# A change to a kernel

A Trainium2 kernel in raw Bass. Each change is traced through the code before it is run; then its result is given, and at the end why.

## The inputs

From the reference program:

~~~python
D_MODEL = 1024
BATCH = 1
SEQ = 512
DEPTH = 2
DEC_BATCH = 8
DEC_SEQ = 8
PAST_LEN = 1024
PAGE_SIZE = 128
N_A = DEPTH // 2
N_B = DEPTH - N_A
DN_HEADS = 6
DN_DK = 128
DN_DV = 128
DN_CONV = 4
DN_CHUNK = 64
DN_QKV = DN_HEADS * (2 * DN_DK + DN_DV)
DN_WIDTH = DN_HEADS * DN_DV
SB_HEADS = 12
SB_DH = 64
SB_WIDTH = SB_HEADS * SB_DH
SB_BIAS_INIT = -9.0
Q_BLOCK = 128
N_MEM = 256
MEM_HEADS = 4
MEM_DH = 64
MEM_WIDTH = MEM_HEADS * MEM_DH
D_FF = 2816
FFN_CONV = 3
EPS = 1e-6
A_DN_COLS = DN_QKV + DN_WIDTH + 2 * DN_HEADS
A_IN_COLS = A_DN_COLS + MEM_WIDTH
A_MIX = DN_WIDTH + MEM_WIDTH
B_IN_COLS = SB_WIDTH + MEM_WIDTH
B_MIX = SB_WIDTH + MEM_WIDTH
kernel_name = "yoco_deltanet_stickbreaking_decoder_step"
~~~

The reference program's inputs, by name, type and shape:

~~~text
x_prompt: float32 [1, 512, 1024]
x_sample: float32 [8, 8, 1024]
mem_prompt: float32 [1, 256, 1024]
cache_k: float32 [80, 128, 12, 64]
cache_v: float32 [80, 128, 12, 64]
page_table: int32 [8, 8]
cache_mem_k: float32 [2, 8, 256, 4, 64]
cache_mem_v: float32 [2, 8, 256, 4, 64]
state_dn: float32 [1, 8, 6, 128, 128]
state_dn_conv: float32 [1, 8, 3, 2304]
state_ffn_conv: float32 [2, 8, 2, 5632]
norm_mix_pre: float32 [2, 1024]
norm_mix_post: float32 [2, 1024]
norm_ffn_pre: float32 [2, 1024]
norm_ffn_post: float32 [2, 1024]
w_in_a: float32 [1, 1024, 3340]
w_out_a: float32 [1, 1024, 1024]
dn_conv_w: float32 [1, 4, 2304]
dn_a_log: float32 [1, 6]
dn_dt_bias: float32 [1, 6]
dn_o_gain: float32 [1, 128]
kv_norm: float32 [1024]
w_kv: float32 [1024, 1536]
w_in_b: float32 [1, 1024, 1024]
w_out_b: float32 [1, 1024, 1024]
sb_bias: float32 [1, 12]
mem_norm: float32 [2, 1024]
w_mem_kv: float32 [2, 1024, 512]
ffn_w_up: float32 [2, 1024, 5632]
ffn_conv_w: float32 [2, 3, 5632]
ffn_conv_b: float32 [2, 5632]
ffn_w_down: float32 [2, 2816, 1024]
~~~

## The kernel

This version passes the check below. Parts that the changes do not touch are left out, as marked.

~~~python
from contextlib import ExitStack
import numpy as np
import concourse.bass as bass
from concourse import mybir
from concourse.alu_op_type import AluOpType as ALU
ACT = mybir.ActivationFunctionType
F32 = mybir.dt.float32
F32R = mybir.dt.float32r
I32 = mybir.dt.int32
AX_X = mybir.AxisListType.X
P = 128
D_MODEL = 1024
KD = D_MODEL // P
SEQ = 512
DEC_B, DEC_T = 8, 8
NS = DEC_B * DEC_T
NT = SEQ + NS
HALF = NT // 2
DN_H = 6
QKV = 3 * DN_H
DN_TAPS, FF_TAPS = 4, 3
FF = 2816 // P
SB_H, DH = 12, 64
SBC = SB_H * DH // P
MEMC = 2
N_MEM = 256
PAGES = 8
NC = PAGES + 1
QC = 2 * DEC_T
ZW = PAGES * P + NS
SLOT = KD * P
# ... lines 32 to 35 left out
NCH = SEQ // P
KVR = SBC * NT + NCH * SBC * P + SBC * P
ARENA = (QKV + DN_H + 2 * KD) * NT + KVR
CH = ARENA // NT
LEVELS = 7
LEVELS_S = 3
class Steps:
    def __init__(self, sem, names):
        self.sem, self.names, self.n, self.next = sem, names, len(names), 0
    def mark(self, name):
        assert self.names[self.next % self.n] == name, (name, self.names[self.next % self.n])
        self.next += 1
# ... lines 48 to 53 stand in the diff
    f = lambda m: m.astype(np.float32)
    neg = lambda m: np.where(m, 0.0, NEG).astype(np.float32)
    levels = [f((s >> (l + 1) == t >> (l + 1)) & (((t >> l) & 1) == 1) & (((s >> l) & 1) == 0))
              for l in range(LEVELS)]
    common = np.concatenate([np.ones((P, P), np.float32), f(s == t)], 1)
    dn = np.concatenate(levels + [f(s <= t), neg(s <= t), f(same8 & (s <= t)), neg(same8 & (s <= t)), f(same8)], 1)
    b, col = np.arange(DEC_B)[None, :, None], np.arange(NS)[None, None, :]
    new = neg((col // DEC_T == b) & (col % DEC_T < s[:, :, None] % DEC_T)).reshape(P, -1)
    sb = np.concatenate([f(s >= t), neg(s < t), np.zeros((P, SEQ - P), np.float32), new], 1)
    return common, dn, sb
UNIT_PLAN = [("mem0", 4), ("mem1", 4), ("in_a", QKV + DN_H + MEMC), ("out_a", KD), ("up0", 2 * FF), ("down0", 3 * KD),
             ("v", SBC), ("k", SBC), ("in_b", SBC + MEMC), ("out_b", KD), ("up1", 2 * FF), ("down1", 3 * KD)]
UNITS = dict(UNIT_PLAN)
# ... lines 67 to 82 left out
def build(nc, d):
    with ExitStack() as ctx:
# ... lines 85 to 88 left out
        PB = ctx.enter_context(nc.psum_tensor("PB", [P, 8, 512], F32))
        hT = sb("hT", P, KD, NT)
        at = nc.sbuf_base
        arena = sb("arena", P, ARENA)
        BIG, MIX, XN = (QKV + DN_H), (QKV + DN_H) + KD, (QKV + DN_H) + 2 * KD
        big = arena[:, 0:BIG * NT]
        allv = arena[:, 0:CH * NT].rearrange("p (c n) -> p c n", n=NT)
        mixT, xnT = allv[:, BIG:MIX, :], allv[:, MIX:XN, :]
# ... lines 97 to 99 left out
        membuf = sb("membuf", P, 4 * SLOT)
# ... lines 101 to 116 left out
        sbias = sb("sbias", P, 2)
        biash = sb("biash", P, SB_H)
        pages = sb("pages", 1, DEC_B * PAGES, dt=I32)
        ones, ident = common[:, 0:P], common[:, P:2 * P]
# ... lines 121 to 124 left out
        strict8 = pconst[:, P + SEQ:P + SEQ + DEC_B * NS]
# ... lines 126 to 140 left out
        onec = small[:, 32:33]
# ... lines 142 to 148 left out
        kvT = kvr[:, 0:SBC * NT].rearrange("p (c n) -> p c n", c=SBC)
        o = SBC * NT
        vtok = kvr[:, o:o + NCH * SBC * P].rearrange("p (t n) -> p t n", t=NCH)
# ... lines 152 to 165 left out
        kv_stored, mkv_stored, queries = sem("kv_stored"), sem("mkv_stored"), sem("queries")
# ... lines 167 to 169 left out
        def store(eng, out, src):
            eng.dma_start(out, src).then_inc(stored, 16)
# ... lines 172 to 185 left out
        xflat = xnT[:, :, :].rearrange("p c n -> p (c n)")
# ... lines 187 to 208 left out
        def steps(prefix, table):
            return {e: Steps(sem(f"{prefix}_{e}"), names.split()) for e, names in table.items()}
# ... lines 211 to 263 left out
        def act_stats(act, name, src, n=NT, after=None):
            j = stat[name] - 1
            for k in range(KD):
                if j * KD + k >= 2:
                    act.wait_ge(sq_summed, j * KD + k - 1)
                if after:
                    act.wait_ge(hid, HID[after] - KD + k + 1)
                nc.scalar.activation(sq[:, k % 2, 0:n], src[:, k, 0:n], ACT.Square).then_inc(sq_ready, 1)
            act.wait_ge(sq_summed, (j + 1) * KD)
            before = {"mem": 0, "mix_pre0": applied["mem1"], "mix_post1": applied["mix_pre1"]}
# ... lines 274 to 281 left out
        def dve_apply(dve, stat_name, name, src, dst, n=NT):
# ... lines 283 to 290 left out
        def dve_residual(dve, name):
            src = downv if name.startswith("ffn") else outv
# ... lines 293 to 334 left out
        def pe_split(pe, name):
            u0, s0 = UNIT0[name], SPLIT0[name]
# ... lines 337 to 343 left out
        def pe_down(pe, name):
            u0, s0 = UNIT0[name], SPLIT0[name]
# ... lines 346 to 357 left out
        def pe_plain(pe, name, x, n=NT, swap=False, count=2, first=0):
            u0 = UNIT0[name] + first
            def unit(i, k):
# ... lines 361 to 367 left out
                else:
                    for t in range(-(-n // P)):
                        m = min(P, n - t * P)
                        dst = PB[0:m, k, t * P:(t + 1) * P] if t < 4 else PB[0:m, 2 + k, 0:P]
# ... lines 372 to 382 left out
        def act_evac(act, name, place, count, first=0, scale=1.0, func=ACT.Copy, split=True, split_end=True):
            u0 = UNIT0[name] + first
            def turn(i, ahead):
                for k in range(2):
                    act.wait_ge(unit_done, 2 * i + (u0 + k + 1))
                    for dst, src in place(i, k):
                        last = nc.scalar.activation(dst, src, func, scale=scale)
                    last.then_inc(evacuated, 1)
                    if ahead:
                        act_hi(act, name, i, k, first + 2)
# ... lines 393 to 400 left out
        def row(a, c, lo=0, hi=NT):
            if isinstance(c, int):
                return a[:, c, lo:hi]
            return a[:, bass.ds(c, 1), lo:hi].rearrange("p a n -> p (a n)")
# ... lines 405 to 407 left out
        def act_down(act, name):
            u0 = UNIT0[name]
            def turn(i, end):
                for m in range(2):
                    for third in range(3):
                        w = 3 * m + third
                        act.wait_ge(unit_done, 6 * i + (u0 + w + 1))
                        if third == 2:
                            for b in range(2):
                                last = nc.scalar.activation(row(downv, 2 * i + m, b * HALF, (b + 1) * HALF),
                                                            PB[:, 2 * b + m, 0:HALF], ACT.Copy)
                            last.then_inc(evacuated, 3)
                        if not (end and w >= 4):
                            act_hi(act, name, 3 * i, w % 2, w // 2 * 2 + 2)
# ... lines 422 to 427 left out
        def act_conv(act, name, taps, units):
            pad, u0, cb = taps - 1, UNIT0[name], conv_base[name]
            with act.Fori(0, units // 2) as i:
                for k in range(2):
# ... lines 432 to 443 left out
                    elif k == 0:
                        act.wait_ge(conv_done, 2 * i + (cb + k + 3))
                        act.wait_ge(y_ready, i + (cb // 2 + 1))
                        nc.scalar.activation(gate, acc[:, k, :], ACT.Gelu_apprx_tanh,
                                             bias=scalar_of(ffw[:, int(name[-1]), :, :], 2 * i, FF_TAPS)).then_inc(gated, 1)
                    else:
                        act.sem_inc(gated, 1)
        def dve_conv(dve, name, taps, units):
            cb, u0 = conv_base[name], UNIT0[name]
            wts = dnw if name == "in_a" else ffw[:, int(name[-1]), :, :]
            base = dv.value
# ... lines 455 to 486 left out
        def pool_conv(pool, name, taps, units):
            pad, cb, u0 = taps - 1, conv_base[name], UNIT0[name]
            st = cstate[:, 0:units * DEC_B * pad].rearrange("p (c b n) -> p c b n", c=units, b=DEC_B)
# ... lines 490 to 590 left out
        def dn_pe(pe, s, c, before, levels, T, sample):
# ... lines 592 to 668 left out
            if not sample:
                for g in G:
                    wait("act", f"wt{g}")
                    for h in range(3 * g, 3 * g + 3):
                        dst = bank(2 + g)[:, h - 3 * g, :]
# ... lines 674 to 677 left out
                for g in G:
                    wait("act", f"vn{g}")
                    for h in range(3 * g, 3 * g + 3):
                        dst = bank(4 + g)[:, h - 3 * g, :]
# ... lines 682 to 690 left out
            else:
                wait("pool", "qd")
                wait("dve", "vb1")
                for h in range(DN_H):
# ... lines 695 to 699 left out
                    dst = PB[0:T, 2 + h % 2, 0:P]
# ... lines 701 to 705 left out
                    dst = bank(4 + h // 3, P, T)[:, h % 3, :]
# ... lines 707 to 775 left out
        def dn_dve(dve, s, c, before, levels, T, sample, cols, out):
# ... lines 777 to 814 left out
            for l in range(1, levels):
                for g in G:
                    if l < levels - 1:
# ... lines 818 to 820 left out
                        nc.vector.tensor_tensor(heads(Tm, g, T, T), heads(Tm, g, T, T), bank(2 + g, T, T),
                                                ALU.subtract).then_inc(S_, mark(f"x{l}_{g}"))
                    wait("pe", f"xt{l}_{g}")
                    wait("dve", f"tt0{g}" if l == 1 else f"xt{l - 1}_{g}")
                    nc.vector.tensor_tensor(heads(TT, g, T, T), heads(TT, g, T, T), bank(4 + g, T, T),
                                            ALU.subtract).then_inc(S_, mark(f"xt{l}_{g}"))
            if not sample:
                for h in range(DN_H):
                    g = h // 3
                    wait("pe", f"s{g}")
                    nc.vector.scalar_tensor_tensor(out=Sst[:, h, :], in0=Sst[:, h, :], scalar=eg[:, h, T - 1:T],
                                                   in1=bank(6 + g)[:, h % 3, :], op0=ALU.mult, op1=ALU.add).then_inc(S_, mark(f"s{h}"))
            else:
                for h in range(DN_H):
# ... lines 835 to 846 left out
                    nc.vector.tensor_tensor(S8[h % 2].rearrange("p b n -> p (b n)"), S8[h % 2].rearrange("p b n -> p (b n)"),
                                            PB[:, 6:8, :].rearrange("p a n -> p (a n)"), ALU.add).then_inc(S_, mark(f"sn{h}"))
# ... lines 849 to 887 left out
        def dn_run(eng, e, fn, extra):
            eng.sem_inc(dn_p[e].sem, dn_p[e].n)
            eng.sem_inc(dn_s[e].sem, dn_s[e].n)
# ... lines 891 to 904 left out
        def pe_mem(pe, layer):
# ... lines 906 to 908 left out
            pe.sem_inc(s["pe"].sem, s["pe"].n)
            with pe.Fori(0, NCH) as t:
                pe.wait_ge(s["pool"].sem, s["pool"].at("st", t))
# ... lines 912 to 935 left out
            pe.sem_inc(s["pe"].sem, s["pe"].n)
            pe.wait_ge(s["pool"].sem, s["pool"].at("qz"))
            for g in G:
                pe.wait_ge(sp_["act"].sem, sp_["act"].at("o", NCH - 1))
# ... lines 940 to 960 left out
        def act_mem(act, layer):
            s, ss_ = ma[layer]
            act.sem_inc(s["act"].sem, s["act"].n)
            with act.Fori(0, NCH) as t:
                act.wait_ge(s["dve"].sem, s["dve"].at("mx", t))
                act.wait_ge(s["pe"].sem, s["pe"].at("tr", t - 1))
                for h in range(4):
                    nc.scalar.activation(prob[:, h, :], PB[:, h // 2, (h % 2) * N_MEM:(h % 2 + 1) * N_MEM], ACT.Exp,
                                         bias=vmax[:, h:h + 1], accum_out=vsum[:, h:h + 1]).then_inc(
# ... lines 970 to 972 left out
                nc.scalar.activation(probT[:, :, :], PB[:, 2:4, :].rearrange("p a (x t) -> p (a x) t", t=P),
                                     ACT.Copy).then_inc(s["act"].sem, s["act"].mark("tc"))
                act.wait_ge(s["pe"].sem, s["pe"].at("av", t))
                nc.scalar.activation(mixT[:, 6:8, bass.ds(t * P, P)], PB[:, 6, 0:2 * P].rearrange("p (f t) -> p f t", f=2),
                                     ACT.Copy).then_inc(s["act"].sem, s["act"].mark("o"))
            s = ss_
            act.sem_inc(s["act"].sem, s["act"].n)
            for g in G:
# ... lines 981 to 983 left out
                nc.scalar.activation(prob[:, 0, :], PB[:, 0, 0:N_MEM], ACT.Exp, bias=vmax[:, 0:1],
                                     accum_out=vsum[:, 0:1]).then_inc(s["act"].sem, s["act"].mark("e0"))
                act.wait_ge(s["pe"].sem, s["pe"].at("tr", g))
                nc.scalar.activation(probT[:, 0:2, :], PB[:, 2, 0:2 * P].rearrange("p (x t) -> p x t", x=2),
                                     ACT.Copy).then_inc(s["act"].sem, s["act"].mark("tc"))
                act.wait_ge(s["pe"].sem, s["pe"].at("av", g))
                for e in range(2):
                    for f in range(MEMC):
                        last = nc.scalar.activation(
                            mixT[64 * e:64 * e + 64, 6 + f, SEQ + 32 * g:SEQ + 32 * g + 32].rearrange("p (b t) -> p b t", b=4),
                            PB[64 * e:64 * e + 64, 6, f * 64:(f + 1) * 64].rearrange("p (b x) -> p b x", b=4)[:, :, 8 * e:8 * e + 8],
                            ACT.Copy)
                    last.then_inc(s["act"].sem, s["act"].mark(f"o{e}"))
        def dve_mem(dve, layer):
            s, ss_ = ma[layer]
            dve.sem_inc(s["dve"].sem, s["dve"].n)
            with dve.Fori(0, NCH) as t:
# ... lines 1001 to 1010 left out
            dve.sem_inc(s["dve"].sem, s["dve"].n)
            for g in G:
# ... lines 1013 to 1015 left out
                dve.wait_ge(s["act"].sem, s["act"].at("e0", g))
# ... lines 1017 to 1020 left out
        def pool_mem(pool, layer):
            s, ss_ = ma[layer]
            pool.sem_inc(ss_["pool"].sem, ss_["pool"].n)
            for h in range(4):
                e = h % 2
                last = nc.gpsimd.tensor_copy(qmblk[64 * e:64 * e + 64, h // 2, :, 8 * h:8 * h + 8],
                                             mq[64 * e:64 * e + 64, h // 2, SEQ:NT].rearrange("p (b t) -> p b t", b=DEC_B))
            last.then_inc(ss_["pool"].sem, ss_["pool"].mark("qz"))
            pool.wait_ge(ss_["pool"].sem, ss_["pool"].at("qz"))
            pool.sem_inc(s["pool"].sem, s["pool"].n)
            with pool.Fori(0, NCH) as t:
# ... lines 1032 to 1039 stand in the diff
        sP = [sbs[:, 2560:3840], membuf[:, 0:1280]]
# ... lines 1041 to 1080 stand in the diff
            with act.Fori(0, SBC) as i:
                for e in range(2):
                    act.wait_ge(s["dve"].sem, s["dve"].at(f"m{e}", i))
                    nc.scalar.activation(sP[e], sP[e], ACT.Exp).then_inc(s["act"].sem, s["act"].mark(f"e{e}"))
                    act.wait_ge(s["act"].sem, s["act"].at(f"e{e}", i))
                    nc.scalar.activation(sP[e], sP[e], ACT.Ln, bias=onec).then_inc(s["act"].sem, s["act"].mark(f"l{e}"))
                for e in range(2):
                    act.wait_ge(s["dve"].sem, s["dve"].at(f"d{e}", i))
                    nc.scalar.activation(zP[e], zP[e], ACT.Exp).then_inc(s["act"].sem, s["act"].mark(f"w{e}"))
                act.wait_ge(s["pe"].sem, s["pe"].at("v1", i))
                nc.scalar.activation(mixT[:, bass.ds(i, 1), 0:SEQ].rearrange("p a n -> p (a n)"), PB[:, 6, :],
                                     ACT.Copy).then_inc(s["act"].sem, s["act"].mark("o"))
        def dve_sbp(dve):
            s = spr
# ... lines 1095 to 1172 stand in the diff
                for w, (f0, f1) in enumerate(SETS):
                    for c in range(NC):
                        for f in range(f0, f1):
                            g, n = f - f0, P if c < PAGES else NS
                            v = vpage[:, c, f * P:(f + 1) * P] if c < PAGES else vnew64[0:NS, f * P:(f + 1) * P]
# ... lines 1178 to 1266 stand in the diff
            return lambda i, k: [(mkv[:, layer, 1, :, k * P:(k + 1) * P], PB[:, k, 0:N_MEM].rearrange("p (t n) -> p t n", t=2))]
        def v_place(i, k):
            col = bass.ds((2 * i + k) * P, P)
            return [(vtok[:, :, col], PB[:, k, :].rearrange("p (t n) -> p t n", t=NCH)),
                    (vnew64[0:NS, col], PB[0:NS, 2 + k, 0:P])]
        @block.tensor
        def _(pe):
            mn = [bigv[:, 0:KD, :], bigv[:, KD:2 * KD, :]]
            pe.wait_ge(mem_loaded, MEM_LOADS)
            pe_stats(pe, "mem", N_MEM)
# ... lines 1277 to 1288 left out
            for layer in range(2):
                if layer:
                    pe_stats(pe, "kv")
                    pe.wait_ge(normed, applied["kv"])
                    pe_plain(pe, "v", PLACE["k"][0], swap=True, count=SBC)
# ... lines 1294 to 1306 left out
        def _(act):
            act.sem_inc(gated, 2)
# ... lines 1309 to 1337 left out
            for layer in range(2):
                if layer:
# ... lines 1340 to 1351 left out
                    act.wait_ge(ssm["act"].sem, ssm["act"].at("m", DEC_B - 1))
# ... lines 1353 to 1372 left out
        def _(dve):
            dve.sem_inc(conv_done, 2)
            dve.sem_inc(y_ready, 1)
# ... lines 1376 to 1404 left out
        def _(pool):
# ... lines 1406 to 1408 left out
            nc.gpsimd.memset(onec, 1.0).then_inc(zeroed, 1)
            nc.gpsimd.memset(rawp[:, :, 0:DN_TAPS - 1], 0.0).then_inc(pads_zeroed, 1)
            pool.sem_inc(tail_kept, 2)
# ... lines 1412 to 1437 left out
            for layer in range(2):
                if layer:
                    pool.dma_start(pconst[:, 0:P + SEQ + DEC_B * NS], d["c_sb"]).then_inc(consts_b, 16)
# ... lines 1441 to 1475 left out
        def _(sp):
            def load(s, dst, src):
                sp.dma_start(dst, src).then_inc(s, 16)
# ... lines 1479 to 1484 left out
            def feed(name, first=0, count=None):
                n = UNITS[name] if count is None else count
                def pair(i, first):
                    u0, s0 = UNIT0[name] + first, SPLIT0[name] + first
                    own = first > 0 or not isinstance(i, int)
                    for k in range(2):
                        if (name if own else AFTER.get(name)) in PLAIN:
                            sp.wait_ge(unit_done, 2 * i + (u0 + k - 1))
                        elif u0:
                            sp.wait_ge(lo_ready, 2 * i + (s0 + k - 1))
                        r = 2 * i + (u0 + k)
                        src = d["w8"][r] if isinstance(r, int) else d["w8"][bass.ds(r, 1), :, :].rearrange("a p n -> p (a n)")
                        sp.dma_start(ring[:, k, :], src).then_inc(w_full[k], 16)
# ... lines 1498 to 1514 left out
            load(loaded, sbias[:, :], d["sb_bias_rows"])
# ... lines 1516 to 1518 left out
            sp.wait_ge(evacuated, UNIT0["in_a"])
            store(sp, d["o_mkv"], mkv[:, :, :, :, :].rearrange("p l w c n -> p (l w c n)"))
            feed("out_a", count=2)
            sp.wait_ge(unit_done, UNIT0["out_a"])
            for h in range(2):
                sp.dma_start(S8[h], d["state_dn"][h]).then_inc(s8_in[h], 16)
            sp.wait_ge(dn_p["dve"].sem, dn_p["dve"].at("s5", NCH - 1))
            store(sp, d["o_dns_p"], Sst[:, :, :])
            for h in range(DN_H):
                sp.wait_ge(dn_s["dve"].sem, dn_s["dve"].at(f"sn{h}"))
                sp.dma_start(d["o_dns_s"][h], S8[h % 2]).then_inc(s8_out, 16)
                if h + 2 < DN_H:
                    sp.wait_ge(s8_out, 16 * (h + 1))
                    sp.dma_start(S8[h % 2], d["state_dn"][h + 2]).then_inc(s8_in[h % 2], 16)
            sp.wait_ge(s8_out, 16 * DN_H)
            def mem_load(layer, g):
                sp.dma_start(km[:, :, :, :].rearrange("p b c m -> p b (c m)"),
                             d["cache_mk"][layer, 4 * g:4 * g + 4].rearrange("b p n -> p b n")).then_inc(mem_in, 16)
                sp.dma_start(vm[:, :, :, :].rearrange("p b c m -> p b (c m)"),
                             d["cache_mv"][layer, 4 * g:4 * g + 4].rearrange("b p n -> p b n")).then_inc(mem_in, 16)
            mem_load(0, 0)
            sp.wait_ge(ma[0][1]["pe"].sem, ma[0][1]["pe"].at("av", 0))
            mem_load(0, 1)
            feed("out_a", first=2, count=KD - 2)
            feed("up0")
            feed("down0")
            feed("v")
            feed("k")
            def page_loads(b):
# ... lines 1548 to 1556 stand in the diff
            sp.wait_ge(evacuated, UNIT0["in_b"])
            sp.dma_start(d["o_k"], kvT[:, :, :]).then_inc(kv_stored, 16)
            sp.dma_start(d["o_v"], vtok[:, :, :]).then_inc(kv_stored, 16)
            sp.dma_start(d["o_vs"], vnew64[0:NS, :]).then_inc(kv_stored, 16)
            sp.wait_ge(unit_done, UNIT0["out_b"])
            mem_load(1, 0)
            feed("out_b", count=2)
            page_loads(0)
            sp.wait_ge(ma[1][1]["pe"].sem, ma[1][1]["pe"].at("av", 0))
            mem_load(1, 1)
            with sp.Fori(1, DEC_B) as b:
# ... lines 1568 to 1571 left out
            sp.wait_ge(hid, HID["ffn_post1"])
            store(sp, d["o_y"].rearrange("c p n -> p c n"), hT[:, :, :])
            sp.wait_ge(kv_stored, 16 * 3)
            sp.wait_ge(stored, n_stored[0])
def kernel(**inputs):
# ... lines 1577 to 1592 left out
    def bias_rows(b):
        r = np.zeros((2, 4, 4, DEC_T), b.dtype)
# ... lines 1595 to 1655 left out
~~~

## The check

Each version is built for the chip and then run in the instruction-level simulator with its race detector on. The run must end, and the outputs must be finite and agree with the reference within bounds. A version can fail by a data race, a semaphore race, a deadlock, NaN or inf, wrong values, a read of memory that it has not written, or a refusal by the build. The simulator fills memory that was never written with NaN and refuses most reads of bytes that still belong to an earlier tile.

## Change 1, to the kernel above

~~~diff
--- before.py
+++ after.py
@@ -48,6 +48,13 @@
         return 1
     def at(self, name, turn=0):
         return (turn + 1) * self.n + self.names.index(name) + 1
+    def skip(self, eng, turn, *names):
+        for name in names:
+            self.mark(name)
+        before = self.at(names[0], turn) - 1
+        if before:
+            eng.wait_ge(self.sem, before)
+        eng.sem_inc(self.sem, len(names))
 def constants():
     s, t = np.arange(P)[:, None], np.arange(P)[None, :]
     same8 = s // 8 == t // 8
@@ -1032,8 +1039,8 @@
                 pool.wait_ge(s["pe"].sem, s["pe"].at("sc", t - 1))
                 nc.gpsimd.tensor_copy(mqst, mq[:, :, bass.ds(t * P, P)]).then_inc(s["pool"].sem, s["pool"].mark("st"))
         spr = steps("sbp", dict(
-            pe="z0 z1 c0 c1 v0 v1", act="e0 l0 e1 l1 w0 w1 o",
-            dve="z0 m0 z1 m1 s0 s1 d0 d1", pool="st"))
+            pe="c0 c1 v0 z v1", act="e0 l0 e1 l1 w0 w1 o",
+            dve="z0 m0 s0 z1 m1 s1 d0 d1", pool="v qk"))
         zoff = [0, 512, 896, 1152]
         sbs = xs_[:, 0:4608]
         zP = [sbs[:, 0:1280], sbs[:, 1280:2560]]
@@ -1041,40 +1048,50 @@
         qst, kst = membuf[:, 1280:1792], membuf[:, 1792:2304]
         vstP = membuf[:, 2304:2816].rearrange("p (j n) -> p j n", j=NCH)
         zb = [(0, 0), (1, 0), (2, 0), (2, 256)]
-        def region(base, j):
+        def region(e, j):
             b, c = zb[j]
-            return PB[:, base + b, c:c + SEQ - j * P]
+            return PB[:, 3 * (1 - e) + b, c:c + SEQ - j * P]
         def zreg(a, j, lo=0):
             return a[:, zoff[j] + lo:zoff[j] + SEQ - j * P]
         def pe_sbp(pe):
-            s = spr
-            pe.sem_inc(s["pe"].sem, s["pe"].n)
-            with pe.Fori(0, SBC) as i:
-                pe.wait_ge(s["pool"].sem, s["pool"].at("st", i))
+            s = spr["pe"]
+            def scores(i):
+                pe.wait_ge(spr["pool"].sem, spr["pool"].at("qk", i - 1))
+                for j in range(NCH):
+                    for e in range(2):
+                        last = nc.tensor.matmul(region(e, j), kst[64 * e:64 * e + 64, j * P:(j + 1) * P],
+                                                qst[64 * e:64 * e + 64, j * P:SEQ], start=True, stop=True)
+                last.then_inc(s.sem, s.mark("z"))
+            def turn(i, end):
                 for e in range(2):
-                    pe.wait_ge(s["dve"].sem, s["dve"].at("z1", i - 1) if e == 0 else s["dve"].at("z0", i))
+                    pe.wait_ge(spr["dve"].sem, spr["dve"].at(f"s{e}", i))
                     for j in range(NCH):
-                        last = nc.tensor.matmul(region(0, j), kst[64 * e:64 * e + 64, j * P:(j + 1) * P],
-                                                qst[64 * e:64 * e + 64, j * P:SEQ], start=True, stop=True)
-                    last.then_inc(s["pe"].sem, s["pe"].mark(f"z{e}"))
-                for e in range(2):
-                    pe.wait_ge(s["dve"].sem, s["dve"].at(f"s{e}", i))
-                    pe.wait_ge(s["dve"].sem, s["dve"].at("d1", i - 1) if e == 0 else s["dve"].at("d0", i))
-                    for j in range(NCH):
-                        r = region(3, j)
+                        r = region(e, j)
                         nc_after = list(range(j + 1, NCH))
                         last = nc.tensor.matmul(r, suffix, zreg(sP[e], j), start=True, stop=not nc_after)
                         for jj in nc_after:
                             last = nc.tensor.matmul(r[:, (jj - j) * P:], ones, zreg(sP[e], jj), start=False,
                                                     stop=jj == NCH - 1)
-                    last.then_inc(s["pe"].sem, s["pe"].mark(f"c{e}"))
+                    last.then_inc(s.sem, s.mark(f"c{e}"))
                 for e in range(2):
-                    pe.wait_ge(s["act"].sem, s["act"].at(f"w{e}", i))
-                    pe.wait_ge(s["act"].sem, s["act"].at("o", i - 1))
+                    pe.wait_ge(spr["act"].sem, spr["act"].at(f"w{e}", i))
+                    if e == 0:
+                        pe.wait_ge(spr["pool"].sem, spr["pool"].at("v", i))
                     for j in range(NCH):
                         last = nc.tensor.matmul(PB[64 * e:64 * e + 64, 6, j * P:SEQ], vstP[:, j, 64 * e:64 * e + 64],
                                                 zreg(zP[e], j), start=j == 0, stop=j == NCH - 1)
-                    last.then_inc(s["pe"].sem, s["pe"].mark(f"v{e}"))
+                    last.then_inc(s.sem, s.mark(f"v{e}"))
+                    if e == 0 and end:
+                        s.skip(pe, i, "z")
+                    elif e == 0:
+                        pe.wait_ge(spr["dve"].sem, spr["dve"].at("d1", i))
+                        scores(i + 1)
+            s.skip(pe, -1, "c0", "c1", "v0")
+            scores(0)
+            s.skip(pe, -1, "v1")
+            with pe.Fori(0, SBC - 1) as i:
+                turn(i, False)
+            turn(SBC - 1, True)
         def act_sbp(act):
             s = spr
             act.sem_inc(s["act"].sem, s["act"].n)
@@ -1095,78 +1112,98 @@
             dve.sem_inc(s["dve"].sem, s["dve"].n)
             with dve.Fori(0, SBC) as i:
                 for e in range(2):
-                    dve.wait_ge(s["pe"].sem, s["pe"].at(f"z{e}", i))
-                    dve.wait_ge(s["pe"].sem, s["pe"].at(f"v{e}", i - 1))
+                    dve.wait_ge(s["pe"].sem, s["pe"].at("v1" if e else "z", i - 1))
                     bias = biash[:, bass.ds(2 * i + e, 1)]
                     for j in range(NCH):
-                        last = nc.vector.scalar_tensor_tensor(out=zreg(zP[e], j), in0=region(0, j), scalar=bias,
+                        last = nc.vector.scalar_tensor_tensor(out=zreg(zP[e], j), in0=region(e, j), scalar=bias,
                                                               in1=strict[:, 0:SEQ - j * P], op0=ALU.add, op1=ALU.add)
                     last.then_inc(s["dve"].sem, s["dve"].mark(f"z{e}"))
                     dve.wait_ge(s["dve"].sem, s["dve"].at(f"z{e}", i))
                     nc.vector.tensor_scalar(sP[e], zP[e], 40.0, None, ALU.min).then_inc(s["dve"].sem, s["dve"].mark(f"m{e}"))
-                for e in range(2):
                     dve.wait_ge(s["act"].sem, s["act"].at(f"l{e}", i))
                     nc.vector.tensor_tensor(sP[e], sP[e], zP[e], ALU.max).then_inc(s["dve"].sem, s["dve"].mark(f"s{e}"))
                 for e in range(2):
                     dve.wait_ge(s["pe"].sem, s["pe"].at(f"c{e}", i))
                     for j in range(NCH):
-                        last = nc.vector.tensor_tensor(zreg(zP[e], j), zreg(zP[e], j), region(3, j), ALU.subtract)
+                        last = nc.vector.tensor_tensor(zreg(zP[e], j), zreg(zP[e], j), region(e, j), ALU.subtract)
                     last.then_inc(s["dve"].sem, s["dve"].mark(f"d{e}"))
         def pool_sbp(pool):
-            s = spr
-            pool.sem_inc(s["pool"].sem, s["pool"].n)
-            with pool.Fori(0, SBC) as i:
-                pool.wait_ge(s["pe"].sem, s["pe"].at("v1", i - 1))
-                nc.gpsimd.tensor_copy(qst, mixT[:, bass.ds(i, 1), 0:SEQ].rearrange("p a n -> p (a n)"))
-                nc.gpsimd.tensor_copy(kst, kvT[:, bass.ds(i, 1), 0:SEQ].rearrange("p a n -> p (a n)"))
-                nc.gpsimd.tensor_copy(vstP, vtok[:, :, bass.ds(i * P, P)]).then_inc(s["pool"].sem, s["pool"].mark("st"))
-        ssm = steps("sbs", dict(pe="z " + " ".join(f"t{u}" for u in range(5)) + " v r",
-                                act="z0 z1 e0 l0 e1 l1 w0 w1 t0 t2 t4 o m",
-                                dve="k0 k1 m0 m1 s0 c0 s1 c1 d0 d1 t1 t3", pool="q"))
+            s = spr["pool"]
+            def queries_keys(i):
+                nc.gpsimd.tensor_copy(qst, row(mixT, i, 0, SEQ))
+                nc.gpsimd.tensor_copy(kst, row(kvT, i, 0, SEQ)).then_inc(s.sem, s.mark("qk"))
+            def values(i):
+                pool.wait_ge(spr["pe"].sem, spr["pe"].at("v1", i - 1))
+                nc.gpsimd.tensor_copy(vstP, vtok[:, :, bass.ds(i * P, P)]).then_inc(s.sem, s.mark("v"))
+            s.skip(pool, -1, "v")
+            queries_keys(0)
+            with pool.Fori(0, SBC - 1) as i:
+                values(i)
+                queries_keys(i + 1)
+            values(SBC - 1)
+            s.skip(pool, SBC - 1, "qk")
+        ssm = steps("sbs", dict(pe="t0 t1 z t2 t3 t4 v r", act="t0 z0 t2 z1 t4 e0 l0 e1 l1 o m w0 w1",
+                                dve="t1 k0 m0 t3 k1 m1 s0 c0 s1 c1 d0 d1", pool="q"))
         kpage = big[:, 0:PAGES * SBC * P].rearrange("p (c n) -> p c n", c=PAGES)
         vpage = big[:, PAGES * SBC * P:2 * PAGES * SBC * P].rearrange("p (c n) -> p c n", c=PAGES)
         k_in, v_in = sem("k_in"), sem("v_in")
         SROWS = [P, P // 2]
         PAST = PAGES * P
-        zS = [xflat[0:SROWS[w], w * ZW:(w + 1) * ZW] for w in range(2)]
+        zSb = [[xflat[0:SROWS[w], (2 * x + w) * ZW:(2 * x + w + 1) * ZW] for w in range(2)] for x in range(2)]
         sS = [membuf[0:SROWS[w], w * ZW:(w + 1) * ZW] for w in range(2)]
         TW = P + P // 2
-        wT = membuf[:, 0:NC * TW].rearrange("p (c r) -> p c r", c=NC)
+        wT = membuf[:, 2 * ZW:2 * ZW + NC * TW].rearrange("p (c r) -> p c r", c=NC)
         oS = big[:, 12288:12288 + 2 * P]
         qs = big[:, 12288 + 2 * P:12288 + 2 * P + SBC * 32].rearrange("p (f x) -> p f x", f=SBC)
         SETS = [(0, 4), (4, SBC)]
         units_of = [(0, 2), (2, 4), (4, 6), (6, PAGES - 1), (PAGES - 1, NC)]
+        def sbs_run(eng, turn):
+            turn(-1, 1, False, True)
+            with eng.Fori(0, DEC_B // 2 - 1) as i:
+                for x in range(2):
+                    turn(2 * i + x, x, True, True)
+            turn(DEC_B - 2, 0, True, True)
+            turn(DEC_B - 1, 1, True, False)
         def pe_sbs(pe):
-            s = ssm
-            pe.sem_inc(s["pe"].sem, s["pe"].n)
-            with pe.Fori(0, DEC_B) as b:
-                pe.wait_ge(k_in, b * (16 * PAGES) + 16 * PAGES)
-                pe.wait_ge(s["pool"].sem, s["pool"].at("q", b))
-                pe.wait_ge(s["act"].sem, s["act"].at("z1", b - 1))
-                for w, (f0, f1) in enumerate(SETS):
-                    for span in range(3):
-                        for f in range(f0, f1):
-                            g = f - f0
-                            if span < 2:
-                                rhs = kpage[:, 4 * span:4 * span + 4, f * P:(f + 1) * P]
-                                dst = PB[32 * g:32 * g + 32, 2 * w + span, :].rearrange("p (c n) -> p c n", c=4)
-                            else:
-                                rhs, dst = kvT[:, f, SEQ:NT], PB[32 * g:32 * g + 32, 4, w * NS:(w + 1) * NS]
-                            last = nc.tensor.matmul(dst, qs[:, f, :], rhs, start=True, stop=True)
-                last.then_inc(s["pe"].sem, s["pe"].mark("z"))
-                for u, (c0, c1) in enumerate(units_of):
-                    if u >= 2:
-                        e = "act" if u % 2 == 0 else "dve"
-                        pe.wait_ge(s[e].sem, s[e].at(f"t{u - 2}", b))
-                    elif u == 0:
-                        pe.wait_ge(s["act"].sem, s["act"].at("w1", b))
-                    for c in range(c0, c1):
-                        n = P if c < PAGES else NS
-                        for w in range(2):
-                            o = (c - c0) * TW + w * P
-                            last = nc.tensor.transpose(PB[0:n, 5 + u % 2, o:o + SROWS[w]], zS[w][:, c * P:c * P + n],
-                                                       ident[0:SROWS[w], 0:SROWS[w]])
-                    last.then_inc(s["pe"].sem, s["pe"].mark(f"t{u}"))
+            s, S = ssm, ssm["pe"]
+            def transpose(b, x, u):
+                c0, c1 = units_of[u]
+                for c in range(c0, c1):
+                    n = P if c < PAGES else NS
+                    for w in range(2):
+                        o = (c - c0) * TW + w * P
+                        last = nc.tensor.transpose(PB[0:n, 5 + u % 2, o:o + SROWS[w]], zSb[x][w][:, c * P:c * P + n],
+                                                   ident[0:SROWS[w], 0:SROWS[w]])
+                last.then_inc(S.sem, S.mark(f"t{u}"))
+            def turn(b, x, now, after):
+                if now:
+                    pe.wait_ge(s["act"].sem, s["act"].at("w1", b - 1))
+                    transpose(b, x, 0)
+                    transpose(b, x, 1)
+                else:
+                    S.skip(pe, b, "t0", "t1")
+                if after:
+                    pe.wait_ge(k_in, b * (16 * PAGES) + 32 * PAGES)
+                    pe.wait_ge(s["pool"].sem, s["pool"].at("q", b))
+                    for w, (f0, f1) in enumerate(SETS):
+                        for span in range(3):
+                            for f in range(f0, f1):
+                                g = f - f0
+                                if span < 2:
+                                    rhs = kpage[:, 4 * span:4 * span + 4, f * P:(f + 1) * P]
+                                    dst = PB[32 * g:32 * g + 32, 2 * w + span, :].rearrange("p (c n) -> p c n", c=4)
+                                else:
+                                    rhs, dst = kvT[:, f, SEQ:NT], PB[32 * g:32 * g + 32, 4, w * NS:(w + 1) * NS]
+                                last = nc.tensor.matmul(dst, qs[:, f, :], rhs, start=True, stop=True)
+                    last.then_inc(S.sem, S.mark("z"))
+                else:
+                    S.skip(pe, b, "z")
+                if not now:
+                    return S.skip(pe, b, "t2", "t3", "t4", "v", "r")
+                for u in (2, 3, 4):
+                    e = "act" if u % 2 == 0 else "dve"
+                    pe.wait_ge(s[e].sem, s[e].at(f"t{u - 2}", b))
+                    transpose(b, x, u)
                 pe.wait_ge(s["act"].sem, s["act"].at("t4", b))
                 pe.wait_ge(s["dve"].sem, s["dve"].at("t3", b))
                 pe.wait_ge(v_in, b * (16 * PAGES) + 16 * PAGES)
@@ -1178,89 +1215,115 @@
                             last = nc.tensor.matmul(PB[32 * g:32 * g + 32, 7, w * P:(w + 1) * P],
                                                     wT[0:n, c, w * P + 32 * g:w * P + 32 * g + 32], v,
                                                     start=c == 0, stop=c == NC - 1)
-                last.then_inc(s["pe"].sem, s["pe"].mark("v"))
+                last.then_inc(S.sem, S.mark("v"))
                 pe.wait_ge(s["act"].sem, s["act"].at("o", b))
                 for w in range(2):
                     last = nc.tensor.transpose(PB[:, 5, w * P:w * P + SROWS[w]], oS[0:SROWS[w], w * P:(w + 1) * P],
                                                ident[0:SROWS[w], 0:SROWS[w]])
-                last.then_inc(s["pe"].sem, s["pe"].mark("r"))
+                last.then_inc(S.sem, S.mark("r"))
+            sbs_run(pe, turn)
         def sbs_t_evac(u):
             c0, c1 = units_of[u]
             parts = [(c0, c1, P)] if c1 < NC else [(c0, PAGES, P), (PAGES, NC, NS)]
             return [(wT[0:n, a:b, :], PB[0:n, 5 + u % 2, (a - c0) * TW:(b - c0) * TW].rearrange("p (c r) -> p c r", c=b - a))
                     for a, b, n in parts]
         def act_sbs(act):
-            s = ssm
-            S_, mark = s["act"].sem, s["act"].mark
-            act.sem_inc(S_, s["act"].n)
-            with act.Fori(0, DEC_B) as b:
-                wait = lambda e, name, it=b: act.wait_ge(s[e].sem, s[e].at(name, it))
-                wait("pe", "z")
-                for w in range(2):
-                    r = SROWS[w]
-                    nc.scalar.activation(zS[w][:, 0:PAST], PB[0:r, 2 * w:2 * w + 2, :].rearrange("p a n -> p (a n)"),
-                                         ACT.Identity, bias=sbias[0:r, w:w + 1])
-                    nc.scalar.activation(zS[w][:, PAST:ZW], PB[0:r, 4, w * NS:(w + 1) * NS], ACT.Identity,
-                                         bias=sbias[0:r, w:w + 1]).then_inc(S_, mark(f"z{w}"))
-                for w in range(2):
-                    wait("dve", f"m{w}")
-                    nc.scalar.activation(sS[w], sS[w], ACT.Exp).then_inc(S_, mark(f"e{w}"))
-                    wait("act", f"e{w}")
-                    nc.scalar.activation(sS[w], sS[w], ACT.Ln, bias=onec[0:SROWS[w], :]).then_inc(S_, mark(f"l{w}"))
-                for w in range(2):
-                    wait("dve", f"d{w}")
-                    nc.scalar.activation(zS[w], zS[w], ACT.Exp).then_inc(S_, mark(f"w{w}"))
-                for u in range(0, len(units_of), 2):
+            s, S = ssm, ssm["act"]
+            def turn(b, x, now, after):
+                zn = zSb[1 - x]
+                wait = lambda e, name: act.wait_ge(s[e].sem, s[e].at(name, b))
+                def transposed(u):
+                    if not now:
+                        return S.skip(act, b, f"t{u}")
                     wait("pe", f"t{u}")
-                    wait("dve", "d1")
                     for dst, src in sbs_t_evac(u):
                         last = nc.scalar.activation(dst, src, ACT.Copy)
-                    last.then_inc(S_, mark(f"t{u}"))
-                wait("pe", "v")
-                nc.scalar.activation(oS[:, 0:P], PB[:, 7, 0:P], ACT.Copy)
-                nc.scalar.activation(oS[0:P // 2, P:2 * P], PB[0:P // 2, 7, P:2 * P], ACT.Copy).then_inc(S_, mark("o"))
-                wait("pe", "r")
-                for e in range(2):
-                    for w, (f0, f1) in enumerate(SETS):
-                        src = PB[64 * e:64 * e + 64, 5, w * P:w * P + SROWS[w]].rearrange("p (g x) -> p g x", x=32)
-                        last = nc.scalar.activation(mixT[64 * e:64 * e + 64, f0:f1, bass.ds(b * DEC_T + SEQ, DEC_T)],
-                                                    src[:, :, 8 * e:8 * e + 8], ACT.Copy)
-                last.then_inc(S_, mark("m"))
+                    last.then_inc(S.sem, S.mark(f"t{u}"))
+                def scores(w):
+                    if not after:
+                        return S.skip(act, b, f"z{w}")
+                    r = SROWS[w]
+                    wait("pe", "z")
+                    nc.scalar.activation(zn[w][:, 0:PAST], PB[0:r, 2 * w:2 * w + 2, :].rearrange("p a n -> p (a n)"),
+                                         ACT.Identity, bias=sbias[0:r, w:w + 1])
+                    nc.scalar.activation(zn[w][:, PAST:ZW], PB[0:r, 4, w * NS:(w + 1) * NS], ACT.Identity,
+                                         bias=sbias[0:r, w:w + 1]).then_inc(S.sem, S.mark(f"z{w}"))
+                transposed(0)
+                scores(0)
+                transposed(2)
+                scores(1)
+                transposed(4)
+                for w in range(2):
+                    if not after:
+                        S.skip(act, b, f"e{w}", f"l{w}")
+                        continue
+                    wait("dve", f"m{w}")
+                    nc.scalar.activation(sS[w], sS[w], ACT.Exp).then_inc(S.sem, S.mark(f"e{w}"))
+                    wait("act", f"e{w}")
+                    nc.scalar.activation(sS[w], sS[w], ACT.Ln, bias=onec[0:SROWS[w], :]).then_inc(S.sem, S.mark(f"l{w}"))
+                if now:
+                    wait("pe", "v")
+                    nc.scalar.activation(oS[:, 0:P], PB[:, 7, 0:P], ACT.Copy)
+                    nc.scalar.activation(oS[0:P // 2, P:2 * P], PB[0:P // 2, 7, P:2 * P], ACT.Copy).then_inc(S.sem, S.mark("o"))
+                    wait("pe", "r")
+                    for e in range(2):
+                        for w, (f0, f1) in enumerate(SETS):
+                            src = PB[64 * e:64 * e + 64, 5, w * P:w * P + SROWS[w]].rearrange("p (g x) -> p g x", x=32)
+                            last = nc.scalar.activation(mixT[64 * e:64 * e + 64, f0:f1, bass.ds(b * DEC_T + SEQ, DEC_T)],
+                                                        src[:, :, 8 * e:8 * e + 8], ACT.Copy)
+                    last.then_inc(S.sem, S.mark("m"))
+                else:
+                    S.skip(act, b, "o", "m")
+                for w in range(2):
+                    if not after:
+                        S.skip(act, b, f"w{w}")
+                        continue
+                    wait("dve", f"d{w}")
+                    nc.scalar.activation(zn[w], zn[w], ACT.Exp).then_inc(S.sem, S.mark(f"w{w}"))
+            sbs_run(act, turn)
         def dve_sbs(dve):
-            s = ssm
-            S_, mark = s["dve"].sem, s["dve"].mark
-            dve.sem_inc(S_, s["dve"].n)
-            with dve.Fori(0, DEC_B) as b:
-                wait = lambda e, name, it=b: dve.wait_ge(s[e].sem, s[e].at(name, it))
-                for w in range(2):
+            s, S = ssm, ssm["dve"]
+            def turn(b, x, now, after):
+                zn = zSb[1 - x]
+                wait = lambda e, name: dve.wait_ge(s[e].sem, s[e].at(name, b))
+                for w, u in enumerate((1, 3)):
+                    if now:
+                        wait("pe", f"t{u}")
+                        for dst, src in sbs_t_evac(u):
+                            last = nc.vector.tensor_copy(dst, src)
+                        last.then_inc(S.sem, S.mark(f"t{u}"))
+                    else:
+                        S.skip(dve, b, f"t{u}")
+                    if not after:
+                        S.skip(dve, b, f"k{w}", f"m{w}")
+                        continue
                     wait("act", f"z{w}")
-                    nc.vector.tensor_tensor(zS[w][:, PAST:ZW], zS[w][:, PAST:ZW],
-                                            strict8[0:SROWS[w], bass.ds(b * NS, NS)], ALU.add).then_inc(S_, mark(f"k{w}"))
-                wait("pe", "v", b - 1)
-                for w in range(2):
+                    nc.vector.tensor_tensor(zn[w][:, PAST:ZW], zn[w][:, PAST:ZW],
+                                            strict8[0:SROWS[w], bass.ds((b + 1) * NS, NS)], ALU.add).then_inc(
+                                                S.sem, S.mark(f"k{w}"))
                     wait("dve", f"k{w}")
-                    nc.vector.tensor_scalar(sS[w], zS[w], 40.0, None, ALU.min).then_inc(S_, mark(f"m{w}"))
+                    nc.vector.tensor_scalar(sS[w], zn[w], 40.0, None, ALU.min).then_inc(S.sem, S.mark(f"m{w}"))
+                if not after:
+                    return S.skip(dve, b, "s0", "c0", "s1", "c1", "d0", "d1")
                 for w in range(2):
                     wait("act", f"l{w}")
-                    nc.vector.tensor_tensor(sS[w], sS[w], zS[w], ALU.max).then_inc(S_, mark(f"s{w}"))
+                    nc.vector.tensor_tensor(sS[w], sS[w], zn[w], ALU.max).then_inc(S.sem, S.mark(f"s{w}"))
                     wait("dve", f"s{w}")
                     back = sS[w][:, ::-1]
-                    nc.vector.tensor_tensor_scan(back, back, back, 0.0, ALU.add, ALU.max).then_inc(S_, mark(f"c{w}"))
+                    nc.vector.tensor_tensor_scan(back, back, back, 0.0, ALU.add, ALU.max).then_inc(S.sem, S.mark(f"c{w}"))
                 for w in range(2):
                     wait("dve", f"c{w}")
-                    nc.vector.tensor_tensor(zS[w], zS[w], sS[w], ALU.subtract).then_inc(S_, mark(f"d{w}"))
-                for u in (1, 3):
-                    wait("pe", f"t{u}")
-                    for dst, src in sbs_t_evac(u):
-                        last = nc.vector.tensor_copy(dst, src)
-                    last.then_inc(S_, mark(f"t{u}"))
+                    nc.vector.tensor_tensor(zn[w], zn[w], sS[w], ALU.subtract).then_inc(S.sem, S.mark(f"d{w}"))
+            sbs_run(dve, turn)
         def pool_sbs(pool):
-            s = ssm
-            pool.sem_inc(s["pool"].sem, s["pool"].n)
-            with pool.Fori(0, DEC_B) as b:
-                pool.wait_ge(s["pe"].sem, s["pe"].at("z", b - 1))
+            S = ssm["pool"]
+            def queries(b):
                 nc.gpsimd.tensor_copy(qs[:, :, 0:QC], qblk[:, :, bass.ds(b, 1), :].rearrange("p f a x -> p f (a x)")).then_inc(
-                    s["pool"].sem, s["pool"].mark("q"))
+                    S.sem, S.mark("q"))
+            queries(0)
+            with pool.Fori(0, DEC_B - 1) as b:
+                pool.wait_ge(ssm["pe"].sem, ssm["pe"].at("z", b - 1))
+                queries(b + 1)
         def mem_place(layer, which):
             if which == 0:
                 return lambda i, k: [(mkv[:, layer, 0, k, :], PB[:, k, 0:N_MEM])]
@@ -1548,9 +1611,9 @@
                 at = [sp.value_load(pages[0:1, b * PAGES + j:b * PAGES + j + 1] if isinstance(b, int)
                                     else pages[0:1, bass.ds(b * PAGES + j, 1)],
                                     min_val=0, max_val=d["kpages"].shape[0] - 1) for j in range(PAGES)]
-                for cache, dst, s, used in (("kpages", kpage, k_in, "z"), ("vpages", vpage, v_in, "v")):
+                for cache, dst, s, used, turn in (("kpages", kpage, k_in, "z", b - 2), ("vpages", vpage, v_in, "v", b - 1)):
                     if not isinstance(b, int):
-                        sp.wait_ge(ssm["pe"].sem, ssm["pe"].at(used, b - 1))
+                        sp.wait_ge(ssm["pe"].sem, ssm["pe"].at(used, turn))
                     for j in range(PAGES):
                         sp.dma_start(dst[:, j, :], d[cache][bass.ds(at[j], 1), :, :].rearrange("a p n -> p (a n)")).then_inc(s, 16)
             feed("in_b")
~~~

### Trace

1. Hunks in order.
   - `Steps.skip`: marks names, waits on the engine's own semaphore, then adds `len(names)`.
   - `steps("sbp")`: new step orders, n = 5 (pe), 8 (dve), 2 (pool).
   - `region(e, j)`: banks 3-5 for e=0, banks 0-2 for e=1, now holding both scores and suffix sums.
   - `pe_sbp`: scores for head pair i+1 issued between v0 and v1 of i.
   - `dve_sbp`: one loop for z, m, s; new waits.
   - `pool_sbp`: `qst`/`kst` split from `vstP`.
   - `steps("sbs")`, `zSb` (two buffers in `xflat`), `wT` moved up in `membuf`, `sbs_run` with turns -1..7.
   - `pe_sbs`, `act_sbs`, `dve_sbs`, `pool_sbs` rewritten as a pipeline.
   - `page_loads`: the K load waits on turn b-2.

2. Does `skip` keep each semaphore monotone? `before = self.at(names[0], turn) - 1` waits for everything marked earlier. PE prefill: skip adds 3 (before = 0), scores(0) makes 4, `s.skip(pe, -1, "v1")` waits 4 and makes 5 = `at("v1", -1)`. Pool: skip makes 1, `qk` makes 2 = `at("qk", -1)`. Final pool skip: `at("qk", 5) - 1` = 13, then 14. No increment can overtake a pending one.

3. Mark order in prefill. PE: c0, c1, v0, z (from `scores` or skip), v1, matching "c0 c1 v0 z v1". DVE: z0 m0 s0 z1 m1 s1 d0 d1, matching. The loop body is traced once with n marks, so `turn(SBC - 1, True)` starts at c0.

4. Can scores(i+1) overwrite data still wanted in PSUM? They write banks 0-5 after `spr["dve"].at("d1", i)`, the last reader of both regions. c0(i) writes banks 3-5 after s0(i), which follows the z0 read; meanwhile DVE z1 reads banks 0-2. c1 writes 0-2 after s1 while d0 reads 3-5. No bank is shared by two engines at once. In `scores` the two row tiles alternate, but e=0 stays in banks 3-5 and e=1 in 0-2, so the skill's PSUM warning about two row tiles in one bank is met. Bank 2/5 holds j=2 and j=3; a later start clears bits, not data, and each j=2 group is closed first.

5. Bank 6: the wait on `o` of i-1 is gone. v0(i) waits w0(i), which ACT issues after o(i-1); the Trainium skill's TensorE page gives ACT a strict FIFO queue. Closed by `s["act"].mark("o")` ending the ACT loop body ahead of the next w0.

6. Prefill staging buffers. `queries_keys(i + 1)` follows `values(i)`, which waits v1(i-1) = 5i+5; z of turn i-1 (scores(i)) is 5i+4, so the old `qst` has been read. `vstP` is rewritten after v1(i-1). v0(i) waits `at("v", i)` = 2i+3, and pool's v of turn i makes exactly that. DVE z0(i) waits `at("z", i - 1)`: scores(i) done and v0(i-1) done with `zP[0]`. z1(i) waits v1(i-1), done with `zP[1]`. m0(i) overwrites `sP[0]` after c0 and c1 of i-1. Closed at i=0, middle and 5.

7. Does prefill deadlock? Pool: qk, v(0), qk(0), v(1) waits v1(0). PE turn 0: c0 waits s0(0), which needs l0 and m0 only; v0 waits w0 and v(0); scores(1) waits qk(0) and d1(0). d1 waits c1, issued before v0. The chain advances.

8. First trip: `queries_keys(0)` no longer waits `at("v1", i - 1)`, and scores(0) no longer waits on DVE's base count. Was that an order that mattered? Those counts came from bare `sem_inc(n)` calls by sequencers. The Trainium skill's PSUM page says such an increment does not signal completion of engine work. The lines between the memory attention, `in_b` and this stage, and the homes of `km`, `vm` and `xs_`, are left out; whether some tenant of `membuf[:, 1280:2304]` is still live there cannot be read. The printed lines show no conflict. The same holds for `queries(0)` writing `qs` unwaited.

9. Space for sbs: ZW = 1088. `zSb` ends at 4·1088 = 4352 of `xflat`'s 8·576 = 4608. `sS` ends at 2176; `wT` spans 2176 to 2176 + 9·192 = 3904, inside 4096. `sS` and `wT` are now disjoint, which is why the DVE wait on v of b-1 could go.

10. Turn -1 (x=1). PE: skip 2, z waits k_in ≥ -128+256 = 128 and q ≥ 1, then 3; the skip waits 3 and adds 5, giving 8. ACT: t0 skipped (1), z0 (2), t2 skipped (3), z1 (4), t4 skipped (5), e0 l0 e1 l1 (9), o and m skipped (11), w0 w1 (13). DVE: t1 skipped, k0, m0, t3 skipped after 3, k1, m1, then s0 c0 s1 c1 d0 d1. All follow the declared orders; `zn = zSb[0]`, `strict8` index 0, correct for batch 0.

11. Middle turn b=2, x=0. PE waits w1(1): `zSb[0]` holds batch 2 and ACT has read banks 0-4, 5 and 7 of turn 1. t0 goes to bank 5, t1 to 6. z writes banks 0-4 for batch 3 once q(2) = 4 and k_in ≥ 512. t2 waits ACT t0, t3 waits DVE t1, t4 waits ACT t2. ACT z0 writes `zSb[1]` after pe z(2), itself after every batch-1 transpose. `wT` is written after pe t0(2) or t1(2), which PE issues after v(1); the TensorE page states matmuls complete in order. `oS` is rewritten only after m(1), which waited r(1). r writes bank 5 after ACT t4.

12. Cross-engine cycle in turn b? ACT: t0, z0, t2, z1, t4, e0.. needs PE t0, z, t2, t4, and DVE m0, m1. DVE: t1, k0, m0, t3, k1, m1 needs PE t1, t3 and ACT z0, z1. PE t2..t4 need ACT t0, DVE t1, ACT t2. v needs t4, t3; o needs v and the earlier l1; d0 needs l0, l1. Each wait points to an earlier item, so no cycle.

13. Turn 7 (x=1, after False): PE skips z, ACT skips z, e, l, w, DVE skips k, m, s..d1, each after its predecessor. m(7) still lands at `at("m", DEC_B - 1)`, which the visible later wait uses. Parity holds: loop gives b=0..5, then 6 with x=0 and 7 with x=1.

14. Pages: K load of batch b waits `at("z", b - 2)` = 8b-5; that z is the scores of batch b-1, so `kpage` is free. V load waits v(b-1). SP order k1, v1, k2: v1 waits v(0), which needs only batch-0 V and K of batches 0 and 1. Each in-flight set has its semaphore fully counted before the next starts, so the DMA page's warning on shared counts does not bite. Pool `queries(b+1)` waits z(b-1), matching `qs`. Closed.

15. DVE read-after-write: `k{w}` is waited before m, s before c, c before d; s's read of `zn` follows the k wait. `tensor_tensor_scan` operands are unchanged. ACT `w{w}` waits d.

16. No fault is established by the printed lines. The riskiest new access is scores(i+1) landing on both score regions, closed by `pe.wait_ge(spr["dve"].sem, spr["dve"].at("d1", i))`. The residual doubt is the unwaited first `queries_keys(0)` write into `membuf`, which would be a data race if an unseen tenant were live. Forecast: the version passes.

Verdict before the run: it passes the check (chance of passing: 80 in 100).

### Result

The version passed the check.

## Why change 1 passed

A near version failed with a semaphore race:

~~~text
SemaphoreRace: DVE (I-8730) waits for semaphore $164 sbp_pe >= 4, which can be met by PE (I-2387) (incremented it to 3), PE (I-2396) (incremented it to 4) and also by PE (I-2387) (incremented it to 3), PE (I-2397) (incremented it to 5): on hardware the wait may pass after either.
~~~

From that version to this one (the hunks that bear on the fault; 10 others are left out):

~~~diff
--- before.py
+++ after.py
@@ -49,7 +49,10 @@
     def at(self, name, turn=0):
         return (turn + 1) * self.n + self.names.index(name) + 1
-    def skip(self, eng, *names):
+    def skip(self, eng, turn, *names):
         for name in names:
             self.mark(name)
+        before = self.at(names[0], turn) - 1
+        if before:
+            eng.wait_ge(self.sem, before)
         eng.sem_inc(self.sem, len(names))
 def constants():
@@ -1080,11 +1083,11 @@
                     last.then_inc(s.sem, s.mark(f"v{e}"))
                     if e == 0 and end:
-                        s.skip(pe, "z")
+                        s.skip(pe, i, "z")
                     elif e == 0:
                         pe.wait_ge(spr["dve"].sem, spr["dve"].at("d1", i))
                         scores(i + 1)
-            s.skip(pe, "c0", "c1", "v0")
+            s.skip(pe, -1, "c0", "c1", "v0")
             scores(0)
-            s.skip(pe, "v1")
+            s.skip(pe, -1, "v1")
             with pe.Fori(0, SBC - 1) as i:
                 turn(i, False)
~~~

The tightest place is the prefill opening on PE: `s.skip(pe, -1, "c0", "c1", "v0")`, `scores(0)`, `s.skip(pe, -1, "v1")`. The first skip takes `sbp_pe` to 3, the last score matmul to 4 and the second skip to 5. DVE's first turn waits `at("z", -1)` = 0·5 + 3 + 1 = 4.

In the near version `skip` was a bare `eng.sem_inc(self.sem, len(names))`. The message gives two ways to reach 4: I-2387 (3) then I-2396 (4), or I-2387 (3) then I-2397 (5). By the counts, these are the first skip, the z matmul and the `v1` skip. If the `v1` increment lands before the matmul's, the value is already 4 and DVE may read bank 3 while PE is still writing scores.

The deciding rule comes from the message, a wait that different increments can meet. It agrees with the Trainium skill's PSUM page: a sequencer instruction waits only for dispatch of earlier engine work, not completion.

`eng.wait_ge(self.sem, before)` closes it: `at("v1", -1) - 1` = 4, so the increment follows the matmul's completion. The same line covers the other skips, such as turn -1 of `pe_sbs`, where the last skip waits 3. What each of those does without it is not shown: the message names only the prefill wait.

The trace in hindsight. Step 2 decided it: that the `v1` skip "waits 4 and makes 5" is exactly the order whose absence raised the near version's message. Recounted numbers agree: 13 then 14 in pool, 8 and 13 in turn -1, 4352 of 4608, 3904 of 4096, 8b-5. Step 16 ranked the score banks above `skip`, though the near fault lay in `skip`, already closed by step 2. Step 8 rested on left-out lines; the checker raised no race over the first `queries_keys(0)` or `queries(0)` write, which settles that doubt for the check only, not for the chip.

To carry over. When a change fills skipped pipeline steps with a bare `sem_inc` on a semaphore that engine instructions also increment, check that no wait can be met by such an increment in place of an engine increment that the wait counts (a wait for the preceding engine increment's count ahead of the `sem_inc` prevents this), since the sequencer does not wait for completion.
